# A change to a kernel

A Trainium2 kernel in Tile. Each change is traced through the code before it is run; then its result is given, and at the end why.

## The reference

~~~python
import jax, jax.numpy as jnp
from jax import lax
import numpy as np
D_MODEL = 1024
BATCH = 1
SEQ = 1024
DEPTH = 1
GRID_W = 64
N_ATT_HEADS = 8
ATT_HEAD_DIM = 64
D_ATT = N_ATT_HEADS * ATT_HEAD_DIM
WIN_H_MAX = 8
WIN_W = 16
Q_BLOCK_W = 16
KV_BLOCK_W = Q_BLOCK_W + WIN_W
N_COL_BLOCKS = GRID_W // Q_BLOCK_W
D_REC = D_MODEL
N_REC_BLOCKS = 16
REC_BLOCK = D_REC // N_REC_BLOCKS
CONV_W = 4
LRU_C = 8.0
N_DIR = 2
D_FF = 4 * D_MODEL
EPS = 1e-6
D_IN = 3 * D_ATT + 2 * D_REC + 2 * D_MODEL
SPLITS = [int(v) for v in np.cumsum([D_ATT, D_ATT, D_ATT, D_REC, D_REC, D_MODEL])]
kernel_name = "hybrid_natten_rglru_gated_encoder"
def rms_norm(x, g):
    x32 = x.astype(jnp.float32)
    y = x32 * lax.rsqrt(jnp.mean(x32 * x32, axis=-1, keepdims=True) + EPS)
    return (y * g.astype(jnp.float32)).astype(x.dtype)
def neighbourhood_attention(q, k, v, rpb):
    b, s, h, dh = q.shape
    rows = s // GRID_W
    kh = min(WIN_H_MAX, rows)
    r = np.arange(rows)
    row_start = np.clip(r - kh // 2, 0, rows - kh)
    row_idx = row_start[:, None] + np.arange(kh)[None, :]
    n = np.arange(N_COL_BLOCKS)
    col_start = np.clip(n * Q_BLOCK_W - WIN_W // 2, 0, GRID_W - KV_BLOCK_W)
    col_idx = col_start[:, None] + np.arange(KV_BLOCK_W)[None, :]
    qc = n[:, None] * Q_BLOCK_W + np.arange(Q_BLOCK_W)[None, :]
    win_start = np.clip(qc - WIN_W // 2, 0, GRID_W - WIN_W)
    kc = col_idx[:, None, :]
    valid = (kc >= win_start[..., None]) & (kc < win_start[..., None] + WIN_W)
    d_row = row_idx - r[:, None] + (WIN_H_MAX - 1)
    d_col = np.clip(kc - qc[..., None], -(WIN_W - 1), WIN_W - 1) + (WIN_W - 1)
    scale = ATT_HEAD_DIM ** -0.5
    q_blk = (q * scale).reshape(b, rows, N_COL_BLOCKS, Q_BLOCK_W, h, dh).transpose(0, 4, 1, 2, 3, 5)
    k_grid = k.reshape(b, rows, GRID_W, h, dh).transpose(0, 3, 1, 2, 4)
    v_grid = v.reshape(b, rows, GRID_W, h, dh).transpose(0, 3, 1, 2, 4)
    ri = row_idx[:, None, :, None]
    ci = col_idx[None, :, None, :]
    kg = k_grid[:, :, ri, ci]
    vg = v_grid[:, :, ri, ci]
    scores = jnp.einsum('bhrnqd,bhrnikd->bhrnqik', q_blk, kg).astype(jnp.float32)
    bias = rpb.astype(jnp.float32)[:, d_row[:, None, None, :, None], d_col[None, :, :, None, :]]
    scores = scores + bias[None]
    scores = jnp.where(valid[:, :, None, :], scores, -1e30)
    probs = jax.nn.softmax(scores, axis=(-2, -1)).astype(v.dtype)
    out = jnp.einsum('bhrnqik,bhrnikd->bhrnqd', probs, vg)
    return out.transpose(0, 2, 3, 4, 1, 5).reshape(b, s, h * dh)
def centred_depthwise_conv(u, w, bias):
    s = u.shape[1]
    left = CONV_W // 2
    right = CONV_W - 1 - left
    up = jnp.pad(u, ((0, 0), (left, right), (0, 0)))
    out = bias
    for j in range(CONV_W):
        out = out + up[:, j:j + s] * w[j]
    return out
def block_diag_linear(u, w, b):
    bsz, s, c = u.shape
    ub = u.reshape(bsz, s, N_REC_BLOCKS, REC_BLOCK)
    return jnp.einsum('bsnc,ncd->bsnd', ub, w).reshape(bsz, s, c) + b
def rg_lru(u, w_a, b_a, w_i, b_i, lam, reverse):
    r_gate = jax.nn.sigmoid(block_diag_linear(u, w_a, b_a)).astype(jnp.float32)
    i_gate = jax.nn.sigmoid(block_diag_linear(u, w_i, b_i))
    log_a = -LRU_C * r_gate * jax.nn.softplus(-lam.astype(jnp.float32))
    a = jnp.exp(log_a)
    mult = jnp.sqrt(jnp.maximum(-jnp.expm1(2.0 * log_a), 0.0))
    bx = mult * (i_gate * u).astype(jnp.float32)
    def combine(c1, c2):
        a1, b1 = c1
        a2, b2 = c2
        return a1 * a2, a2 * b1 + b2
    _, h = lax.associative_scan(combine, (a, bx), axis=1, reverse=reverse)
    return h.astype(u.dtype)
def setup_inputs(seed: int = 0) -> dict:
    key = jax.random.key(seed)
    ks = jax.random.split(key, 20)
    f32 = jnp.float32
    nrm = lambda k, shape, fan_in: jax.random.normal(k, shape, f32) * (fan_in ** -0.5)
    x = jax.random.normal(ks[0], (BATCH, SEQ, D_MODEL), f32)
    ln1_g = 1.0 + 0.05 * jax.random.normal(ks[1], (DEPTH, D_MODEL), f32)
    w_in = nrm(ks[2], (DEPTH, D_MODEL, D_IN), D_MODEL)
    b_in = 0.02 * jax.random.normal(ks[3], (DEPTH, D_IN), f32)
    rpb = 0.02 * jax.random.normal(ks[4], (DEPTH, N_ATT_HEADS, 2 * WIN_H_MAX - 1, 2 * WIN_W - 1), f32)
    w_att_o = nrm(ks[5], (DEPTH, D_ATT, D_MODEL), D_ATT)
    conv_w = nrm(ks[6], (DEPTH, CONV_W, D_REC), CONV_W)
    conv_b = 0.02 * jax.random.normal(ks[7], (DEPTH, D_REC), f32)
    w_rg_a = nrm(ks[8], (DEPTH, N_DIR, N_REC_BLOCKS, REC_BLOCK, REC_BLOCK), REC_BLOCK)
    b_rg_a = 0.02 * jax.random.normal(ks[9], (DEPTH, N_DIR, D_REC), f32)
    w_rg_i = nrm(ks[10], (DEPTH, N_DIR, N_REC_BLOCKS, REC_BLOCK, REC_BLOCK), REC_BLOCK)
    b_rg_i = 0.02 * jax.random.normal(ks[11], (DEPTH, N_DIR, D_REC), f32)
    a_c = jax.random.uniform(ks[12], (DEPTH, N_DIR, D_REC), f32, 0.9, 0.999)
    a0 = a_c ** (1.0 / LRU_C)
    lru_lambda = jnp.log(a0) - jnp.log1p(-a0)
    w_rec_o = nrm(ks[13], (DEPTH, D_REC, D_MODEL), D_REC)
    w_out = nrm(ks[14], (DEPTH, D_MODEL, D_MODEL), D_MODEL)
    ln2_g = 1.0 + 0.05 * jax.random.normal(ks[15], (DEPTH, D_MODEL), f32)
    w_ff1 = nrm(ks[16], (DEPTH, D_MODEL, D_FF), D_MODEL)
    w_ff2 = nrm(ks[17], (DEPTH, D_FF, D_MODEL), D_FF)
    lnf_g = 1.0 + 0.05 * jax.random.normal(ks[18], (D_MODEL,), f32)
    return {"x": x, "ln1_g": ln1_g, "w_in": w_in, "b_in": b_in, "rpb": rpb,
            "w_att_o": w_att_o, "conv_w": conv_w, "conv_b": conv_b,
            "w_rg_a": w_rg_a, "b_rg_a": b_rg_a, "w_rg_i": w_rg_i, "b_rg_i": b_rg_i,
            "lru_lambda": lru_lambda, "w_rec_o": w_rec_o, "w_out": w_out,
            "ln2_g": ln2_g, "w_ff1": w_ff1, "w_ff2": w_ff2, "lnf_g": lnf_g}
def reference(x, ln1_g, w_in, b_in, rpb, w_att_o, conv_w, conv_b, w_rg_a, b_rg_a,
              w_rg_i, b_rg_i, lru_lambda, w_rec_o, w_out, ln2_g, w_ff1, w_ff2, lnf_g):
    b, s, _ = x.shape
    for l in range(DEPTH):
        h = rms_norm(x, ln1_g[l])
        z = h @ w_in[l] + b_in[l]
        q, k, v, u, y_branch, g_att, g_rec = jnp.split(z, SPLITS, axis=-1)
        q = q.reshape(b, s, N_ATT_HEADS, ATT_HEAD_DIM)
        k = k.reshape(b, s, N_ATT_HEADS, ATT_HEAD_DIM)
        v = v.reshape(b, s, N_ATT_HEADS, ATT_HEAD_DIM)
        y_att = neighbourhood_attention(q, k, v, rpb[l]) @ w_att_o[l]
        u = centred_depthwise_conv(u, conv_w[l], conv_b[l])
        h_fwd = rg_lru(u, w_rg_a[l, 0], b_rg_a[l, 0], w_rg_i[l, 0], b_rg_i[l, 0], lru_lambda[l, 0], False)
        h_bwd = rg_lru(u, w_rg_a[l, 1], b_rg_a[l, 1], w_rg_i[l, 1], b_rg_i[l, 1], lru_lambda[l, 1], True)
        y_rec = ((h_fwd + h_bwd) * jax.nn.gelu(y_branch)) @ w_rec_o[l]
        mixed = jax.nn.sigmoid(g_att) * y_att + jax.nn.sigmoid(g_rec) * y_rec
        x = x + mixed @ w_out[l]
        h2 = rms_norm(x, ln2_g[l])
        x = x + jnp.square(jax.nn.relu(h2 @ w_ff1[l])) @ w_ff2[l]
    return rms_norm(x, lnf_g)
_drawn_inputs = setup_inputs
def setup_inputs(seed=0):
    import zlib
    import numpy as np
    out = dict(_drawn_inputs(seed))
    spreads = {}
    factors = {'rpb': 37.053, 'b_rg_a': 34.065, 'b_rg_i': 25.203}
    for name, (base, spread) in spreads.items():
        noise = np.random.default_rng([zlib.crc32(name.encode()), seed]).standard_normal(out[name].shape)
        drawn = base * np.exp(spread * noise) if base else spread * noise
        out[name] = __import__('jax').numpy.asarray(drawn.astype(out[name].dtype))
    for name, factor in factors.items():
        out[name] = (out[name] * factor).astype(out[name].dtype)
    return out
~~~

## The kernel

This version passes the check below. Parts that the changes do not touch are left out, as marked.

~~~python
import numpy as np
import concourse.bass as bass
from concourse import mybir
F32 = mybir.dt.float32
F32R = mybir.dt.float32r
AF = mybir.ActivationFunctionType
ALU = mybir.AluOpType
AX = mybir.AxisListType
P = 128
S = 1024
D = 1024
KD = 8
# ... lines 13 to 17 left out
NSLOT = 51
NW = 9
# ... lines 20 to 27 left out
COL_START = [0, 8, 24, 32]
BASE = [0, 4]
class VT:
    def __init__(self, name, shape, dt, tag):
        self.name, self.shape, self.dt, self.tag = name, tuple(shape), dt, tag
        self.writes, self.reads, self.ops, self.acc = [], [], set(), []
        self.real = None
        self.slot = None
    def view(self):
        return VA(self, (), tuple((0, n) for n in self.shape), tuple(range(len(self.shape))))
    def __getitem__(self, key):
        return self.view()[key]
    def rearrange(self, *a, **k):
        return self.view().rearrange(*a, **k)
class VA:
    def __init__(self, base, chain, box, dims):
        self.base, self.chain, self.box, self.dims = base, chain, box, dims
    def __getitem__(self, key):
# ... lines 46 to 48 left out
        if dims is not None:
            box, nd = list(box), []
            for i, d in enumerate(dims):
                k = key[i] if i < len(key) else slice(None)
                lo, hi = box[d]
                if isinstance(k, int):
                    box[d] = (lo + k, lo + k + 1)
                else:
                    if k.step is None or k.step == 1:
                        a, b, _ = k.indices(hi - lo)
                        box[d] = (lo + a, lo + b)
                    nd.append(d)
            box, dims = tuple(box), tuple(nd)
        return VA(self.base, self.chain + (("i", key),), box, dims)
    def rearrange(self, pat, **kw):
        return VA(self.base, self.chain + (("r", pat, kw),), self.box, None)
    def real(self):
        v = self.base.real
# ... lines 67 to 69 left out
    def free(self):
        n = 1
        for lo, hi in self.box[1:]:
            n *= hi - lo
# ... lines 74 to 76 left out
SETS = {"Sigmoid": ("sig",), "Tanh": ("sig", "exp", "gelu"), "Exp": ("exp",), "Sqrt": ("sqrt",),
        "Gelu_apprx_tanh": ("gelu",)}
class Op:
    __slots__ = ("eng", "meth", "args", "kw", "pos", "idx", "preds", "npred", "succ", "cost", "alloc", "sets",
                 "start", "end", "ready", "tiles", "bytes", "why", "sim")
class Plan:
    def __init__(self, slots):
# ... lines 84 to 86 left out
        self.late, self.rlate, self.gated = 1e9, 2, False
    def engine(self, name):
        return _Eng(self, name)
    def add(self, eng, meth, args, kw):
        op = Op()
        op.eng, op.meth, op.pos, op.idx = eng, meth, self.pos - self.boost, len(self.ops)
        args = [a.view() if isinstance(a, VT) else a for a in args]
        kw = {k: (a.view() if isinstance(a, VT) else a) for k, a in kw.items()}
        op.args, op.kw = args, kw
        out = kw.get("out", args[0] if args else None)
        wr = [v for v in (out, kw.get("accum_out")) if isinstance(v, VA)]
        rd = [v for v in list(args) + list(kw.values()) if isinstance(v, VA) and all(v is not w for w in wr)]
        op.preds, op.alloc, op.succ = {}, [], []
        op.why = ""
        for v in rd + wr:
            if v.base.tag in ("pm", "pa"):
                for o in v.base.acc:
                    if o.eng != eng:
                        op.preds[o.idx] = 1
                v.base.acc.append(op)
        for v in rd:
            for o, b in v.base.writes:
                if _hit(b, v.box):
                    op.preds[o.idx] = 1
            v.base.reads.append((op, v.box))
            v.base.ops.add(op.idx)
        for v in wr:
            t = v.base
            if not t.ops:
                op.alloc.append(t)
                t.first = op.idx
                if t.tag == "t":
                    self.talloc.append(op.idx)
                elif t.tag not in "scd":
                    if t.tag in self.last_alloc:
                        op.preds.setdefault(self.last_alloc[t.tag], 0)
                    self.last_alloc[t.tag] = op.idx
            for o, b in t.writes:
                if _hit(b, v.box):
                    op.preds[o.idx] = 1
            for o, b in t.reads:
                if o is not op and _hit(b, v.box):
                    op.preds[o.idx] = 1
            t.writes = [(o, b) for o, b in t.writes if not all(x[0] >= y[0] and x[1] <= y[1]
                                                              for x, y in zip(b, v.box))]
            t.writes.append((op, v.box))
            t.ops.add(op.idx)
        op.preds.pop(op.idx, None)
        if eng == "pe":
# ... lines 136 to 142 stand in the diff
        op.sets = None
        n = wr[0].free() if wr else 0
        psum = any(v.base.tag in ("pm", "pa") for v in rd)
        aps = sum(1 for k in ("scale", "bias") if isinstance(kw.get(k), VA))
        if eng == "pe":
            f32 = isinstance(args[1], VA) and args[1].base.dt == F32
            op.cost = (n * 0.84 if meth == "transpose" else (52 if wr[0].box[0][0] else n * 1.68) if f32 else n * 0.417) + 2.6
        elif eng == "act":
            op.cost = n / 1.2 + (50 if psum else 94) + (93 if aps else 0) + (93 if "accum_out" in kw else 0)
            fn = args[2].name if hasattr(args[2], "name") else str(args[2]).split(".")[-1]
            op.sets = SETS.get(fn)
            if op.sets:
                if self.last_tab is not None:
                    op.preds.setdefault(self.last_tab, 0)
                self.last_tab = op.idx
        elif eng == "dve":
            two = meth in ("tensor_copy", "tensor_scalar") and not psum
            aps = sum(1 for a in args[2:] if isinstance(a, VA) and a.free() == 1)
# ... lines 161 to 163 left out
        elif eng == "pool":
# ... lines 165 to 168 left out
        if meth == "dma_start":
            v = (wr + rd)[0]
# ... lines 171 to 174 left out
    def solve(self):
# ... lines 176 to 185 left out
        engs = ("pe", "act", "dve", "pool", "sp")
# ... lines 187 to 192 left out
        dma = [0.0]
# ... lines 194 to 199 left out
        def retry():
            while wait:
# ... lines 202 to 204 left out
                for _, i in todo:
# ... lines 206 to 208 left out
        def admit(op):
            for t in op.alloc:
                if t.slot is None:
# ... lines 212 to 216 left out
                    elif not free[t.tag]:
# ... lines 218 to 235 left out
        while done < len(ops):
# ... lines 237 to 249 left out
            if best is None:
                raise RuntimeError("no order: slots exhausted " + str([(k, v.pos, v.eng, v.meth) for k, v in parked.items()]) + str([(ops[i].pos, ops[i].eng, ops[i].meth, [t.name for t in ops[i].alloc]) for _, i in wait][:8]) + str(sorted({(t.name, left[id(t)]) for o in ops for t in o.tiles if t.tag == "t" and t.slot is not None and left[id(t)] > 0})) + str(ops[self.talloc[tnext[0]]].pos))
# ... lines 252 to 306 left out
def emit(tc, x, prm, wst, wv, wg, watt, wrec, wout, wff1, wff2, tb, bv, lnf, out):
    nc = tc.nc
    from contextlib import ExitStack
    plan = Plan({"t": NSLOT - NW, "w": NW, "s": 48, "pm": 2, "pa": 4, "c": 64, "d": 72})
    pe, act, dve, pool, sp = [plan.engine(e) for e in ("pe", "act", "dve", "pool", "sp")]
    with ExitStack() as ctx:
        uid = [0]
        def nm(s):
            uid[0] += 1
            return f"{s}_{uid[0]}"
        def T(name, dt=F32, shape=(P, 1024)):
            return VT(nm(name), shape, dt, "t")
        def C(name, shape):
            return VT(nm(name), shape, F32, "c")
        def s1(name):
            return VT(nm(name), (P, 1), F32, "s")
        def Dr(name):
            return VT(nm(name), (P, 1024), F32, "d")
        def PM():
            return VT(nm("pm"), (P, 1024), F32, "pm")
        def PA():
            return VT(nm("pa"), (P, 512), F32, "pa")
# ... lines 329 to 333 left out
        def SD(pos, fn, boost=0.0):
            side.append((pos, len(side), fn, boost))
        class Obj:
            pass
        def split(dst_hi, dst_lo, src):
            act.activation(dst_hi, src, AF.Copy)
            dve.tensor_sub(dst_lo, src, dst_hi)
        def wjob(src, shape, use, lead=(22.0, 9.3, 9.0), on_dve=False, tag="w", stag="w"):
            o = Obj()
            def dma():
                o.st = VT(nm("ws"), shape, F32, stag)
                sp.dma_start(o.st, src)
            def hi():
                o.hi = VT(nm("wh"), shape, F32R, tag)
                if on_dve:
                    dve.tensor_copy(o.hi, o.st)
                else:
                    act.activation(o.hi, o.st, AF.Copy)
            def lo():
                o.lo = VT(nm("wl"), shape, F32R, tag)
                dve.tensor_sub(o.lo, o.st, o.hi)
            SD(use - lead[0], dma)
            SD(use - lead[1], hi, 8.0)
            SD(use - lead[2], lo, 8.0)
            return o
# ... lines 359 to 361 left out
        epst = C("epst", [P, 1])
# ... lines 363 to 374 left out
        def softplus():
            lam = pr[:, PC["lam"]:PC["lam"] + 16]
            t0 = C("sp0", [P, 16])
# ... lines 378 to 397 left out
        def rstd_chain(ss, s):
            a = s1("na")
            r = s1("nr")
            u = s1("nu")
            dve.tensor_scalar(a, ss, 1.0 / D, EPS, ALU.mult, ALU.add)
            dve.reciprocal(r, s)
            dve.tensor_scalar(u, r, r, a, ALU.mult, ALU.mult)
            dve.tensor_scalar(u, u, -0.5, 1.5, ALU.mult, ALU.add)
            dve.tensor_mul(r, r, u)
            return r
# ... lines 408 to 436 left out
        def ob_put(dst, src, c0, u):
            cs = slice(u * P, (u + 1) * P)
# ... lines 439 to 454 left out
        def put_D(F, t, ob):
            a, b = F[t], F[t - 4]
            lo, hi = slice(0, 4), slice(4, 8)
# ... lines 458 to 464 left out
        def pjob(o, srcs, p0, p1):
            def dma(j):
                st = VT(nm("ws"), (P, 8, P), F32, "w")
                setattr(o, "w%d" % j, st)
                sp.dma_start(st, srcs[j])
# ... lines 470 to 484 left out
            def sp_(src, nh, nl):
                h, l = T("sh", F32R, (P, 8, P)), T("sl", F32R, (P, 8, P))
                setattr(o, nh, h)
                setattr(o, nl, l)
                split(h, l, getattr(o, src))
# ... lines 490 to 508 left out
        def prod(o, a, ob, b, bank, ev, boost=5.0):
            h = Obj()
            for kk in range(2):
                def run(kk=kk):
                    if kk == 0:
                        h.ps = VT(nm("pm"), (P, 512), F32, "pm") if bank else PA()
                    hi, lo = o.lhs[a]()
                    for k in (2 * kk, 2 * kk + 1):
                        bh, bl = ob[b]["h"][kk][:, k % 2, :], ob[b]["l"][kk][:, k % 2, :]
                        pe.matmul(h.ps, hi[:, k, :], bh, start=(k == 0), stop=False)
                        pe.matmul(h.ps, hi[:, k, :], bl, start=False, stop=False)
                        pe.matmul(h.ps, lo[:, k, :], bh, start=False, stop=(k == 3))
                last = M(run)
            SD(last + 0.1, lambda: ev(o, h.ps), boost)
        lft, rgt = slice(0, 512), slice(512, 1024)
# ... lines 524 to 545 left out
        def pairs(srcs, stores, ob, pre):
            ps_ = []
            for st in stores:
                o = Obj()
                o.r0, o.store = None, st
                ps_.append(o)
            st = here()
            for i in range(pre):
                pjob(ps_[i], srcs[i], st + 4 * i, st + 4 * pre + 10 * i)
            for i0 in range(0, pre, 2):
                g = ps_[i0:min(i0 + 2, pre)]
                for o in g:
                    prod(o, "A11", ob, "B11", 1, ev1, 30.0)
                for o in g:
                    prod(o, "A12", ob, "B21", 1, ev2, 30.0)
            for i, o in enumerate(ps_):
                if i >= pre:
                    pjob(o, srcs[i], here(), here() + 2)
                    prod(o, "A11", ob, "B11", 1, ev1, 10.0)
                prod(o, "S2", ob, "T2", 0, ev6)
                if i >= pre:
                    prod(o, "A12", ob, "B21", 1, ev2)
                prod(o, "S3", ob, "T3", 0, ev7)
                prod(o, "A22", ob, "T4", 0, ev4)
                prod(o, "S1", ob, "T1", 0, ev5)
                prod(o, "S4", ob, "B22", 0, ev3)
        def here():
            return len(main)
# ... lines 574 to 593 left out
        for i in range(4):
            o = Obj()
            wvj.append(o)
            def dma(i=i, o=o):
                o.st = T("ws", F32, (P, 2, 512))
                sp.dma_start(o.st, wv[i])
            def sp_(i=i, o=o):
                o.hi = T("wh", F32R, (P, 2, 512))
                o.lo = T("wl", F32R, (P, 2, 512))
                if i in WD:
                    dve.tensor_copy(o.hi, o.st)
                else:
                    act.activation(o.hi, o.st, AF.Copy)
                dve.tensor_sub(o.lo, o.st, o.hi)
# ... lines 608 to 616 left out
        def put_0(t):
            F1[t] = T("F", F32, (P, 8, P))
            cs = slice(t * P, (t + 1) * P)
            for b in range(2):
                pt = PA()
                ks = range(4 * b, 4 * b + 4)
# ... lines 623 to 655 left out
        for t in range(8):
            def vq(t=t, o=Obj()):
                def run(q):
                    if q == 0:
                        o.ps = PM()
                    ps = o.ps[:, :512]
                    w = wvj[q]
                    for p, wp in (("h", "hi"), ("h", "lo"), ("l", "hi")):
                        for k in (2 * q, 2 * q + 1):
                            pe.matmul(ps, hT.at(p, k, t * P, P), getattr(w, wp)[:, k % 2, :],
                                      start=(k == 0 and p + wp == "hhi"), stop=(k == 7 and p == "l"))
                    if q == 3:
                        if t % 2 == 0:
                            vsb[t // 2] = T("v", F32, (P, 2, 512))
                        dve.tensor_add(vsb[t // 2][:, t % 2, :], ps, bvb)
                        if t % 2 == 0:
                            vd[t // 2] = VT(nm("vd"), (4, P, 512), F32, "d")
                        for n in range(4):
                            for rr in range(2):
                                p0 = rr * 64 + COL_START[n]
                                r0 = (2 * (t % 2) + rr) * 32
                                sp.dma_start(vd[t // 2][n, r0:r0 + 32, :], vsb[t // 2][p0:p0 + 32, t % 2, :])
# ... lines 678 to 698 left out
        def tprod(w, objs, kk=KD, wsel=None):
            o = Obj()
            for k in range(kk):
                def run(k=k):
                    if k == 0:
                        o.ps = PM()
                    wh = w.hi if wsel is None else w.hi[:, wsel]
                    wl = w.lo if wsel is None else w.lo[:, wsel]
                    for b in range(2):
                        c = slice(b * 512, (b + 1) * 512)
                        pe.matmul(o.ps[:, c], wh[:, k, :], objs.at("h", k, b * 512, 512), start=(k == 0), stop=False)
                    for b in range(2):
                        c = slice(b * 512, (b + 1) * 512)
                        pe.matmul(o.ps[:, c], wh[:, k, :], objs.at("l", k, b * 512, 512), start=False, stop=False)
                    for b in range(2):
                        c = slice(b * 512, (b + 1) * 512)
                        pe.matmul(o.ps[:, c], wl[:, k, :], objs.at("h", k, b * 512, 512), start=False, stop=(k == kk - 1))
                o.last = M(run)
            return o
        qs, kh, kl = [None] * 4, [None] * 4, [None] * 4
# ... lines 719 to 766 left out
        tiles = []
# ... lines 768 to 803 left out
        def a_av(o):
# ... lines 805 to 813 left out
            if o.n == 3:
# ... lines 815 to 819 left out
                if o.hd == 1 and o.hf == 1:
                    attd[o.m] = Dr("attd")
                    sp.dma_start(attd[o.m], att[o.m])
        nt = len(tiles)
        for s in range(nt):
            o = tiles[s]
            if o.n == 0:
# ... lines 827 to 829 left out
                else:
                    SD(tiles[s - 8].pos + 3.6, lambda h=h, hf=o.hf: b_load(h, hf))
            SD(o.pos, lambda o=o: a_qk(o))
            nxt = [tiles[s + d].pos if s + d < nt else tiles[-1].pos + (s + d - nt + 1) for d in range(4)]
            SD(nxt[1] + 0.1, lambda o=o: a_norm(o))
            SD(nxt[2] + 0.2, lambda o=o: a_tr(o))
            SD(nxt[3] + 0.3, lambda o=o: a_av(o))
        rec = [None] * 8
        wgj = [None] * 4
        us, ys = {}, {}
        def utask(j):
            w = wjob(wst[8 + j], (P, 8, P), here(), (20.0, 14.0, 13.7), True)
            us[j] = tprod(w, hT)
        def ytask(j):
            w = wjob(wst[16 + j], (P, 8, P), here(), (20.0, 14.0, 13.7), True)
            ys[j] = o = tprod(w, hT)
            def ev():
                o.y = T("y")
                dve.tensor_scalar(o.y, o.ps, col("by", j), None, ALU.add)
            SD(o.last + 0.1, ev, 30.0)
        for j in range(8):
            if j == 0:
                utask(0)
            U = us[j].last - 7
# ... lines 854 to 857 left out
            if j % 2 == 0:
                wgj[j // 2] = wjob(wg[j // 2], (P, 2, 4, P), U + 11, (22.0, 6.3, 6.0), True)
            R = Obj()
            base = U + 7.1
            def at(us, fn, base=base):
                SD(base + us / 1.6, fn)
            def uev(R=R, ou=ou, j=j):
                R.u = T("u")
                act.activation(R.u, ou.ps, AF.Identity, bias=col("bu", j), scale=1.0)
            def conv(R=R, j=j):
                R.uc = T("uc")
                u = R.u
                dve.tensor_scalar(R.uc, u, col("cw", 16 + j), col("cb", j), ALU.mult, ALU.add)
                for jj, sh in ((0, -2), (1, -1), (3, 1)):
                    if sh < 0:
                        d_, s_ = slice(-sh, S), slice(0, S + sh)
                    else:
                        d_, s_ = slice(0, S - sh), slice(sh, S)
                    dve.scalar_tensor_tensor(R.uc[:, d_], u[:, s_], col("cw", jj * 8 + j), R.uc[:, d_],
                                             ALU.mult, ALU.add)
            def ucs(R=R):
                R.hi = T("uh", F32R)
                R.lo = T("ul", F32R)
                dve.tensor_copy(R.hi, R.uc)
                dve.tensor_sub(R.lo, R.uc, R.hi)
            R.g = {}
            def gate_pe(ty, d, R=R, j=j):
                w = wgj[j // 2]
                wh = w.hi[:, j % 2, ty * 2 + d, :]
                wl = w.lo[:, j % 2, ty * 2 + d, :]
                pss = R.g[ty, d] = [PA(), PA()]
                for b in range(2):
                    pe.matmul(pss[b], wh, R.hi[:, b * 512:(b + 1) * 512], start=True, stop=False)
                for b in range(2):
                    pe.matmul(pss[b], wh, R.lo[:, b * 512:(b + 1) * 512], start=False, stop=False)
                for b in range(2):
                    pe.matmul(pss[b], wl, R.hi[:, b * 512:(b + 1) * 512], start=False, stop=True)
            def gate_act(ty, d, R=R, j=j):
                pss = R.g[ty, d]
                g = R.g[ty, d] = T("g")
                for b in range(2):
                    act.activation(g[:, b * 512:(b + 1) * 512], pss[b], AF.Sigmoid,
                                   bias=col("ba" if ty == 0 else "bi", d * 8 + j), scale=1.0)
            def tanh(d, R=R, j=j):
# ... lines 902 to 908 stand in the diff
                R.sq[d] = T("sq")
                act.activation(R.sq[d], R.g[0, d], AF.Square)
            def m2(d, R=R):
                dve.scalar_tensor_tensor(R.th[d], R.sq[d], 1.0, R.th[d], ALU.add, ALU.mult)
            def sqrt(d, R=R):
                act.activation(R.th[d], R.th[d], AF.Sqrt)
            def gelu(R=R, oy=oy, j=j):
                R.ge = oy.y
                act.activation(R.ge, oy.y, AF.Gelu_apprx_tanh)
            def scan(d, R=R):
                bx = R.g[1, d]
                dve.tensor_mul(bx, bx, R.th[d])
                st = slice(None) if d == 0 else slice(None, None, -1)
# ... lines 922 to 928 stand in the diff
            SD(base, uev, 30.0)
            at(1.0, conv)
            at(5.0, ucs)
            for gi, (ty, d) in enumerate(((0, 0), (1, 0), (0, 1), (1, 1))):
                at(7.5 + 2.5 * gi, lambda ty=ty, d=d, f=gate_pe: f(ty, d))
                at(9.3 + 2.5 * gi, lambda ty=ty, d=d, f=gate_act: f(ty, d))
            at(13.0, lambda f=iu: f(0))
            at(17.8, lambda f=iu: f(1))
            at(17.9, lambda f=tanh: f(0))
            at(18.0, lambda f=tanh: f(1))
            at(20.0, lambda f=exp: f(0))
            at(20.1, lambda f=exp: f(1))
            at(22.5, lambda f=sq: f(0))
            at(22.6, lambda f=sq: f(1))
            SD(max(base + 26.0 / 1.6, oy.last + 0.6), gelu)
# ... lines 944 to 950 left out
            SD(max(base + 36 / 1.6, oy.last + 1.5), rmul)
        RE = here()
        aT = [Obj() for _ in range(4)]
        def att_load(k):
            att[k] = T("att")
            sp.dma_start(att[k], attd[k])
        def att_split(k):
            aT[k].hi = T("ah", F32R)
            aT[k].lo = T("al", F32R)
            plan.gated = True
            split(aT[k].hi, aT[k].lo, att[k])
            plan.gated = False
        mt, sg = [None] * 8, [None] * 8
        def g_load(lst, c):
            lst[c % 8] = T("g")
            sp.dma_start(lst[c % 8], gd[c])
        for j in range(8):
            if j == 0:
                for k in range(4):
                    SD(here() - 20 + 2 * k, lambda k=k: att_load(k))
                    SD(here() - 11 + 2 * k, lambda k=k: att_split(k))
            if j % 2 == 0:
                wa = wjob(watt[j // 2], (P, 2, 4, P), here(), (22.0, 10.3, 10.0), True)
            SD(here() - 6, lambda j=j: g_load(mt, j))
# ... lines 975 to 977 left out
            SD(o.last + 0.1, evya, 30.0)
        RO = here()
        rT = [Obj() for _ in range(8)]
        def rec_split(k):
            rT[k].hi = T("rh", F32R)
            rT[k].lo = T("rl", F32R)
            plan.gated = True
            split(rT[k].hi, rT[k].lo, rec[k])
            plan.gated = False
# ... lines 987 to 991 left out
        for j in range(8):
            w = wjob(wrec[j], (P, 8, P), here())
            SD(here() - 6, lambda j=j: g_load(sg, 8 + j))
            o = tprod(w, Full(rT))
            def evyr(o=o, j=j):
                dve.tensor_mul(sg[j], o.ps, sg[j])
                dve.tensor_add(mt[j], sg[j], mt[j])
                for b in range(2):
                    split(mx.at("h", j, b * 512, 512), mx.at("l", j, b * 512, 512), mt[j][:, b * 512:(b + 1) * 512])
            SD(o.last + 0.1, evyr, 30.0)
        x1 = [None] * 8
        x1d = [None] * 8
        WO = here()
        wo = [[None] * 4 for _ in range(2)]
        for c in range(2):
            for q in range(4):
                if c == 0:
                    wo[c][q] = wjob(wout[c, q], (P, 2, 512), WO, (16.0 - 2 * q, 8.3 - 2 * q, 8.0 - 2 * q))
                else:
                    wo[c][q] = wjob(wout[c, q], (P, 2, 512), WO + 16, (16.0 - 2 * q, 12.3 - 2 * q, 12.0 - 2 * q),
                                    tag="t", stag="t")
        def load_x1(t):
            x1[t] = T("x1")
            sp.dma_start(x1[t], x[t * P:(t + 1) * P, :])
        def wo_run(c, t, ks, o):
            if ks[0] == 0:
                o.ps = PA()
            for k in ks:
                lh = mx.at("h", k, t * P, P)
                ll = mx.at("l", k, t * P, P)
                w = wo[c][k // 2]
                pe.matmul(o.ps, lh, w.hi[:, k % 2, :], start=(k == 0), stop=False)
                pe.matmul(o.ps, lh, w.lo[:, k % 2, :], start=False, stop=False)
                pe.matmul(o.ps, ll, w.hi[:, k % 2, :], start=False, stop=(k == 7))
        def wo_ev(c, t, o):
            cs = slice(c * 512, (c + 1) * 512)
            dve.tensor_add(x1[t][:, cs], o.ps, x1[t][:, cs])
        def norm2_a(t, o):
            o.ss = s1("ss")
            o.h = T("h2")
            act.activation(o.h, x1[t], AF.Square, accum_out=o.ss)
            o.s = s1("ns")
            act.activation(o.s, o.ss, AF.Sqrt, bias=epst, scale=1.0 / D)
        def norm2_b(t, o):
            r = rstd_chain(o.ss, o.s)
            dve.tensor_scalar(o.h, x1[t], r, None, ALU.mult)
            x1d[t] = Dr("x1d")
            sp.dma_start(x1d[t], x1[t])
        F2_ = [None] * 8
        ob2 = {}
        def ob_alloc(names):
            for n in names:
                ob2[n] = ob_new(n)
        def put_O(t):
            a, b, u = F2_[t], F2_[t - 4], t - 4
            ob_put(ob2["T2"], a, 4, u)
            ob_put(ob2["T1"], b, 0, u)
            ob_put(ob2["T3"], a, 0, u)
            ob_put(ob2["T4"], b, 4, u)
# ... lines 1051 to 1053 left out
        def ln2(t, i):
            oo = Obj()
# ... lines 1056 to 1059 left out
            if t == 0:
                SD(i + LT + 0.05, lambda: ob_alloc(("B11", "B21")))
            if t < 4:
                SD(i + LT + 0.1, lambda: (ob_put(ob2["B11"], F2_[t], 0, t), ob_put(ob2["B21"], F2_[t], 4, t)))
                return
            if t == 4:
                SD(i + LT + 0.05, lambda: ob_alloc(("B22",)))
                SD(WO + 64, lambda: ob_alloc(("T2", "T1", "T3", "T4")))
            SD(i + LT + 0.1, lambda: put_D(F2_, t, ob2), bo)
            SD(max(i + LT + 0.2, WO + 64.1), lambda: put_O(t), LO)
        LT, LB, LO = 4.8, 25.0, 0.0
        for tg in range(2):
            ts_ = range(tg * 4, tg * 4 + 4)
            os_ = {(c, t): Obj() for t in ts_ for c in range(2)}
            if tg == 0:
                for t in ts_:
                    for ks in ((0, 1), (2, 3), (4, 5)):
                        M(lambda t=t, ks=ks, o=os_[0, t]: wo_run(0, t, ks, o))
                for t in ts_:
                    i = M(lambda t=t, o=os_[0, t]: wo_run(0, t, (6, 7), o))
                    SD(i + 0.1, lambda t=t, o=os_[0, t]: wo_ev(0, t, o))
                order = [(1, t) for t in ts_]
            else:
                order = [(c, t) for t in ts_ for c in range(2)]
            for c, t in order:
                for ks in ((0, 1), (2, 3), (4, 5), (6, 7)):
                    i = M(lambda c=c, t=t, ks=ks, o=os_[c, t]: wo_run(c, t, ks, o))
# ... lines 1087 to 1169 stand in the diff
            plan.pos, plan.boost = p, boost
            fn()
        plan.late = WO
        plan.total = plan.solve()
        pools = {}
        for tag, n in plan.slots.items():
            if tag == "c":
                pools[tag] = ctx.enter_context(tc.tile_pool(name="cp", bufs=1))
            elif tag == "d":
                pools[tag] = ctx.enter_context(tc.tile_pool(name="dp", bufs=1, space=bass.MemoryType.DRAM))
            elif tag in ("pm", "pa"):
                pools[tag] = ctx.enter_context(tc.tile_pool(name=tag, bufs=1, space=bass.MemoryType.PSUM))
            else:
                pools[tag] = ctx.enter_context(tc.tile_pool(name=tag + "p", bufs=1))
        ctx.enter_context(tc.manual_schedule())
        def make(t):
            return pools[t.tag].tile(list(t.shape), t.dt, tag=f"{t.tag}{t.slot}", name=t.name)
        plan.issue(nc, make)
def pack(inp):
# ... lines 1189 to 1198 left out
    def stat(w):
        k, m = w.shape[0] // P, w.shape[1] // P
# ... lines 1201 to 1204 left out
    for ty, nme in enumerate(("w_rg_a", "w_rg_i")):
# ... lines 1206 to 1215 left out
    wff1 = f(stat(inp["w_ff1"][0]))
    wff2 = f(inp["w_ff2"][0])
    rpb = inp["rpb"][0]
    tb = np.full((8, 2, 2, 8, 16, 2, 12, 32), NEG, np.float32)
    for r in range(16):
# ... lines 1221 to 1223 left out
        for n in range(4):
            for c in range(16):
                qc = 16 * n + c
                ws = min(max(qc - 8, 0), 48)
                k0 = ws - COL_START[n]
                e0 = ws - qc + 15
                tb[:, hf, n // 2, r8, c, n % 2, i0:i0 + 8, k0:k0 + 16] = rpb[:, d0:d0 + 8, e0:e0 + 16]
    tb = f(tb.reshape(8, 2, 2, P, 2, 384))
    return {"x": f(inp["x"][0]), "prm": prm, "wst": wst, "wv": wv, "wg": wg, "watt": watt, "wrec": wrec,
            "wout": wout, "wff1": wff1, "wff2": wff2, "tb": tb, "bv": f(b_in[1024:1536]), "lnf": f(inp["lnf_g"])}
def kernel(**inputs):
# ... lines 1235 to 1241 left out
    for name, a in arrs.items():
        arrays[f"in_{name}_dram"] = a
        args.append(nc.dram_tensor(f"in_{name}_dram", a.shape, mybir.dt.from_np(a.dtype), kind="ExternalInput").ap())
    args.append(nc.dram_tensor("out_0_dram", (S, D), F32, kind="ExternalOutput").ap())
# ... lines 1246 to 1249 left out
~~~

## The check

Each version is built for the chip and then run in the instruction-level simulator with its race detector on. The run must end, and the outputs must be finite and agree with the reference within bounds. A version can fail by a data race, a semaphore race, a deadlock, NaN or inf, wrong values, a read of memory that it has not written, or a refusal by the build. The simulator fills memory that was never written with NaN and refuses most reads of bytes that still belong to an earlier tile. Tile gives a tile its slot at its first write; tiles of one tag take their slots in the order in which the code first writes them, while other ready work may be reordered; a deadlock over slots is found when the kernel is built.

## Change 1, to the kernel above

~~~diff
--- before.py
+++ after.py
@@ -136,7 +136,7 @@
             self.mark = op.idx
         elif (eng == "sp" or meth == "memset" or self.gated) and self.mark is not None:
             op.preds.setdefault(self.mark, 0)
-        op.tiles = {v.base for v in rd + wr}
+        op.tiles = list(dict.fromkeys(v.base for v in rd + wr))
         for t in op.tiles:
             if t.first != op.idx:
                 op.preds.setdefault(t.first, 0)
@@ -902,7 +902,7 @@
                 R.th[d] = T("th")
                 act.activation(R.th[d], R.g[0, d], AF.Tanh, scale=spp[:, d * 8 + j:d * 8 + j + 1])
             def iu(d, R=R):
-                pool.tensor_tensor(R.g[1, d], R.g[1, d], R.uc, ALU.mult)
+                dve.tensor_tensor(R.g[1, d], R.g[1, d], R.uc, ALU.mult)
             def exp(d, R=R, j=j):
                 act.activation(R.g[0, d], R.g[0, d], AF.Exp, scale=spn[:, d * 8 + j:d * 8 + j + 1])
             def sq(d, R=R):
@@ -922,7 +922,7 @@
                 dve.tensor_tensor_scan(bx[:, st], R.g[0, d][:, st], bx[:, st], 0.0, ALU.mult, ALU.add)
             def hsum(R=R, j=j):
                 rec[j] = R.g[1, 0]
-                pool.tensor_tensor(rec[j], R.g[1, 0], R.g[1, 1], ALU.add)
+                dve.tensor_tensor(rec[j], R.g[1, 0], R.g[1, 1], ALU.add)
             def rmul(R=R, j=j):
                 dve.tensor_mul(rec[j], rec[j], R.ge)
             R.th, R.sq = {}, {}
@@ -1087,83 +1087,195 @@
                 SD(i + 0.1, lambda c=c, t=t, o=os_[c, t]: wo_ev(c, t, o), 30.0)
                 if c == 1:
                     ln2(t, i)
-        rd = [None] * 32
+        ra, rb, r12, r34 = [[None] * 8 for _ in range(4)]
         def ff_store(i):
+            q, par = i // 2, i % 2
+            o = Obj()
+            def keep(lst, shape, src):
+                if par == 0:
+                    lst[q] = VT(nm("rd"), shape, F32, "d")
+                sp.dma_start(lst[q][:, :, par, :] if len(shape) == 4 else lst[q][:, par, :], src)
             def store(r, half):
-                c = 2 * i + half
                 act.activation(r, r, AF.Relu)
                 act.activation(r, r, AF.Square)
-                rd[c] = Dr("rd")
-                sp.dma_start(rd[c], r)
+                if half == 1:
+                    o.r1 = r
+                    keep(rb, (P, 2, 2, 512), r.rearrange("p (a b) -> p a b", a=2))
+                    return
+                keep(ra, (P, 2, 512), r[:, lft])
+                a, b = T("ra", F32, (P, 2, 512)), T("rb", F32, (P, 2, 512))
+                dve.tensor_add(a[:, 0], r[:, rgt], o.r1[:, rgt])
+                dve.tensor_sub(a[:, 1], a[:, 0], r[:, lft])
+                keep(r12, (P, 2, 2, 512), a)
+                dve.tensor_sub(b[:, 0], r[:, lft], r[:, rgt])
+                dve.tensor_sub(b[:, 1], o.r1[:, lft], a[:, 1])
+                keep(r34, (P, 2, 2, 512), b)
             return store
-        pairs([(wff1[2 * i], wff1[2 * i + 1]) for i in range(16)], [ff_store(i) for i in range(16)], ob2, 4)
-        rr = [Obj() for _ in range(32)]
-        w2 = [None] * 32
+        def hid(i):
+            return 4 * (i // 2) + i % 2
+        pairs([(wff1[hid(i)], wff1[hid(i) + 2]) for i in range(16)], [ff_store(i) for i in range(16)], ob2, 4)
+        acc = {p: [None, None] for p in range(1, 8)}
+        def A(p, tt):
+            return acc[p][tt // 2][:, tt % 2, :]
+        def acc_load(p, t0, cs):
+            for h in range(2):
+                acc[p][h] = T("acc", F32, (P, 2, 512))
+                for e in range(2):
+                    sp.dma_start(acc[p][h][:, e, :], x1d[t0 + 2 * h + e][:, cs])
+        F2 = here()
+        SD(F2 - 2, lambda: acc_load(2, 0, lft))
+        SD(F2 + 6, lambda: acc_load(3, 0, rgt))
+        SD(F2 + 22, lambda: acc_load(7, 4, rgt))
+        SD(F2 + 30, lambda: acc_load(4, 4, lft))
+        def acc_sub():
+            for h in range(2):
+                dve.tensor_sub(acc[4][h], acc[4][h], acc[7][h])
+        SD(F2 + 36, acc_sub)
+        RS = {1: lambda q: ra[q], 2: lambda q: rb[q][:, 0], 4: lambda q: rb[q][:, 1], 5: lambda q: r12[q][:, 0],
+              6: lambda q: r12[q][:, 1], 7: lambda q: r34[q][:, 0], 3: lambda q: r34[q][:, 1]}
+        WB = {1: "B11", 2: "B21", 3: "B22", 4: "T4", 5: "T1", 6: "T2", 7: "T3"}
         fin = Obj()
-        F2 = here()
-        x2 = [None] * 8
-        def reload(t):
-            x2[t] = T("x2")
-            sp.dma_start(x2[t], x1d[t])
-        for t in range(8):
-            SD(F2 - 4 + t, lambda t=t: reload(t))
-        def rjob(k, use, lead):
-            o = rr[k]
-            def dma():
-                o.st = VT(nm("rs"), (P, 1024), F32, "w")
-                sp.dma_start(o.st, rd[k])
-            def sp_():
-                o.hi, o.lo = T("fh", F32R), T("fl", F32R)
-                split(o.hi, o.lo, o.st)
-            SD(use - lead - 8, dma)
-            SD(use - lead, sp_, 8.0)
-        def ff2(ks, last):
+        def final(t, lh, rh, i):
+            o = Obj()
+            def sq(half):
+                if half == 0:
+                    o.h = T("fo")
+                    o.ss = [s1("ss"), s1("ss")]
+                act.activation(o.h[:, (lft, rgt)[half]], (lh, rh)[half](), AF.Square, accum_out=o.ss[half])
+            def root():
+                o.s, o.sum = s1("ns"), s1("ss")
+                dve.tensor_add(o.sum, o.ss[0], o.ss[1])
+                act.activation(o.s, o.sum, AF.Sqrt, bias=epst, scale=1.0 / D)
+                r = rstd_chain(o.sum, o.s)
+                for half in range(2):
+                    cs = (lft, rgt)[half]
+                    dve.scalar_tensor_tensor(o.h[:, cs], (lh, rh)[half](), r, fin.g[:, cs], ALU.mult, ALU.mult)
+                    sp.dma_start(out[t * P:(t + 1) * P, cs], o.h[:, cs])
+            return sq, root
+        def ff2(qs, first, last):
             st = here()
-            nk = len(ks)
-            for q, k in enumerate(ks):
-                ld = (nk - q) * 3.0
-                w2[k] = wjob(wff2[k * P:(k + 1) * P, :], (P, 1024), st, (ld + 9.5, ld + 1.5, ld + 1.2), tag="t")
-                rjob(k, st, ld)
-            for t in range(8):
-                for c in range(2):
-                    def run(t=t, c=c):
-                        ps = PA()
-                        cs = slice(c * 512, (c + 1) * 512)
-                        for q in range(nk):
-                            k = ks[q]
-                            lh = rr[k].hi[:, t * P:(t + 1) * P]
-                            ll = rr[k].lo[:, t * P:(t + 1) * P]
-                            pe.matmul(ps, lh, w2[k].hi[:, cs], start=(q == 0), stop=False)
-                            pe.matmul(ps, lh, w2[k].lo[:, cs], start=False, stop=False)
-                            pe.matmul(ps, ll, w2[k].hi[:, cs], start=False, stop=(q == nk - 1))
-                        dve.tensor_add(x2[t][:, cs], ps, x2[t][:, cs])
+            W = {q: {} for q in qs}
+            nq = len(qs)
+            X = {}
+            order = [1, 6, 7, 5, 4] if last else [1, 2, 3, 5, 7, 6, 4]
+            def wload(q, b):
+                k0, cs = (4 * q if b in ("B11", "B12") else 4 * q + 2), (lft if b in ("B11", "B21") else rgt)
+                W[q][b] = T("w2", F32, (P, 2, 512))
+                sp.dma_start(W[q][b], wff2[k0 * P:(k0 + 2) * P, cs].rearrange("(k p) n -> p k n", p=P))
+            def comb(q, n):
+                w = W[q]
+                if n == "T1":
+                    w[n] = w["B11"]
+                    dve.tensor_sub(w[n], w["B12"], w["B11"])
+                elif n == "T3":
+                    w[n] = w["B12"]
+                    dve.tensor_sub(w[n], w["B22"], w["B12"])
+                elif n == "T2":
+                    w[n] = T("w2", F32, (P, 2, 512)) if last else w["B22"]
+                    dve.tensor_sub(w[n], w["B22"], w["T1"])
+                else:
+                    w[n] = w["T2"] if last else w["B21"]
+                    dve.tensor_sub(w[n], w["B21"], w["T2"])
+            def gate(fn):
+                def run():
+                    plan.gated = True
+                    fn()
+                    plan.gated = False
+                return run
+            def rload(p, q):
+                X[p, q] = o = Obj()
+                o.st = VT(nm("rs"), (P, 2, 512), F32, "w")
+                sp.dma_start(o.st, RS[p](q))
+            def rsplit(p, q):
+                o = X[p, q]
+                o.rh, o.rl = T("rh", F32R, (P, 2, 512)), T("rl", F32R, (P, 2, 512))
+                split(o.rh, o.rl, o.st)
+            def wsplit(p, q):
+                o = X[p, q]
+                o.wh, o.wl = T("wh", F32R, (P, 2, 512)), T("wl", F32R, (P, 2, 512))
+                split(o.wh, o.wl, W[q][WB[p]])
+            for pi, p in enumerate(order + ([2, 3] if last else [])):
+                for qi, q in enumerate(qs):
+                    use = st + 4 * nq * pi - 4 * (nq - 1 - qi)
+                    SD(use - RL, lambda p=p, q=q: rload(p, q))
+                    SD(use - WL, gate(lambda p=p, q=q: wsplit(p, q)))
+                    SD(use - WL + 0.6, gate(lambda p=p, q=q: rsplit(p, q)))
+                    nxt = {1: "T1", 3: "T2", 2: None, 5: None, 7: None, 6: "T4", 4: None}[p]
+                    if last:
+                        nxt = {1: "T2", 6: "T4"}.get(p)
+                    if p == 1:
+                        for e, b in enumerate(("B11", "B12", "B21", "B22")):
+                            SD(use - WLD + 1.5 * e, lambda q=q, b=b: wload(q, b))
+                        SD(use - WL + 0.3, gate(lambda q=q: comb(q, "T1")))
+                        SD(use - WL + 2.3, gate(lambda q=q: comb(q, "T3")))
+                        if last:
+                            SD(use - WL + 2.5, gate(lambda q=q: comb(q, "T2")))
+                    if p == (6 if last else 3):
+                        if not last:
+                            SD(use - WL + 0.3, gate(lambda q=q: comb(q, "T2")))
+                            SD(use - WL + 3.3, gate(lambda q=q: comb(q, "T4")))
+                        else:
+                            SD(use - WL + 0.3, gate(lambda q=q: comb(q, "T4")))
+            def tile(p, tt, ev):
+                h = Obj()
+                for qi, q in enumerate(qs):
+                    def run(qi=qi, q=q):
+                        if qi == 0:
+                            h.ps = PA()
+                        o = X[p, q]
+                        ts = slice(tt * P, (tt + 1) * P)
+                        for c in range(2):
+                            f, l = qi == 0 and c == 0, qi == nq - 1 and c == 1
+                            pe.matmul(h.ps, o.rh[:, c, ts], o.wh[:, c, :], start=f, stop=False)
+                            pe.matmul(h.ps, o.rh[:, c, ts], o.wl[:, c, :], start=False, stop=False)
+                            pe.matmul(h.ps, o.rl[:, c, ts], o.wh[:, c, :], start=False, stop=l)
                     i = M(run)
-                if last:
-                    o = Obj()
-                    def final_a(t=t, o=o):
-                        o.ss = s1("ss")
-                        o.h = T("fo")
-                        act.activation(o.h, x2[t], AF.Square, accum_out=o.ss)
-                        o.s = s1("ns")
-                        act.activation(o.s, o.ss, AF.Sqrt, bias=epst, scale=1.0 / D)
-                    def final_b(t=t, o=o):
-                        r = rstd_chain(o.ss, o.s)
-                        for c in range(2):
-                            cs = slice(c * 512, (c + 1) * 512)
-                            dve.scalar_tensor_tensor(o.h[:, cs], x2[t][:, cs], r, fin.g[:, cs], ALU.mult, ALU.mult)
-                            sp.dma_start(out[t * P:(t + 1) * P, cs], o.h[:, cs])
-                    SD(i + 0.2, final_a)
-                    SD(i + 0.6, final_b)
+                SD(i + 0.1, lambda: ev(p, tt, h.ps), 5.0)
+                return i
+            def ev(p, tt, ps):
+                if first and p in (1, 5, 6):
+                    if tt % 2 == 0:
+                        acc[p][tt // 2] = T("acc", F32, (P, 2, 512))
+                    act.activation(A(p, tt), ps, AF.Copy)
+                    return
+                dve.tensor_add(A(p, tt), ps, A(p, tt))
+            def add(p, q, tt):
+                dve.tensor_add(A(p, tt), A(p, tt), A(q, tt))
+            for p in order:
+                for tt in range(4):
+                    i = tile(p, tt, ev)
+                    if last:
+                        if p == 1:
+                            SD(i + 10, lambda tt=tt: add(2, 1, tt))
+                        if p == 6:
+                            SD(i + 0.2, lambda tt=tt: add(6, 1, tt))
+                        if p == 7:
+                            SD(i + 0.2, lambda tt=tt: add(7, 6, tt))
+                        if p == 5:
+                            SD(i + 0.2, lambda tt=tt: (add(6, 5, tt), add(5, 7, tt)))
+                            SD(i + 4, lambda tt=tt: add(3, 6, tt))
+                        if p == 4:
+                            sq, root = final(4 + tt, lambda tt=tt: A(4, tt), lambda tt=tt: A(5, tt), i)
+                            SD(i + 0.2, lambda tt=tt: add(4, 7, tt))
+                            SD(i + 0.3, lambda f=sq: (f(0), f(1)))
+                            SD(i + 1.5, root)
+            if last:
+                for tt in range(4):
+                    sq, root = final(tt, lambda tt=tt: A(2, tt), lambda tt=tt: A(3, tt), i)
+                    i = tile(2, tt, ev)
+                    SD(i + 0.2, lambda f=sq: f(0), 5.0)
+                    i = tile(3, tt, ev)
+                    SD(i + 0.2, lambda f=sq: f(1), 5.0)
+                    SD(i + 0.6, root, 5.0)
         def load_lnf():
             fin.g = T("lnf")
             sp.dma_start(fin.g, lnf.unsqueeze(0).broadcast_to((P, D)))
-        k0 = 0
-        GR = [2] * 14 + [4]
-        for gi, n in enumerate(GR):
+        RL, WL, WLD = 18, 9, 22
+        GR = [[0, 1], [2, 3], [4, 5], [6, 7]]
+        for gi, cps in enumerate(GR):
             if gi == len(GR) - 1:
-                SD(here() - 8, load_lnf)
-            ff2(list(range(k0, k0 + n)), gi == len(GR) - 1)
-            k0 += n
+                SD(here() + 16, load_lnf)
+            ff2(cps, gi == 0, gi == len(GR) - 1)
         items = [(float(i), -1, fn, 0.0) for i, fn in enumerate(main)] + side
         items.sort(key=lambda z: (z[0], z[1]))
         for p, _, fn, boost in items:
~~~

### Trace

1. Hunks in order.
- `op.tiles`: a set becomes an ordered, de-duplicated list. Only the planner's accounting is touched.
- `iu`: an in-place multiply on `R.g[1, d]` moves from `pool` to `dve`.
- `hsum`: an in-place add on `R.g[1, 0]` moves from `pool` to `dve`.
- `ff_store`: hidden chunks are regrouped by `hid`. The sums for a seven-product scheme are written to DRAM tiles `ra`, `rb`, `r12`, `r34` (tag "d"), using new "t" tiles `a` and `b`.
- FF2: seven accumulators `acc[p]` (two "t" tiles each), residual loads from `x1d`, `acc_sub`, weight combinations in place, "w" staging, `PA` banks, and a new final norm.

2. `op.tiles`. `dict.fromkeys` over `VT` objects, which define no equality, keeps one entry per tile. The members are the same as in the set, so this changes at most an iteration order. Closed.

3. `iu` and `hsum`. Are the operands legal on the new engine? `R.g[1, d]` and `R.uc` are SBUF F32 [128,1024] tiles, written by `gate_act` and `conv`. All start at partition 0, so the Trainium skill's vector hang condition (two SBUF inputs starting in different quadrants) is not met. `add` records each read and write box, so the writers precede. `hsum` writes exactly the elements it reads at equal offsets. Closed.

4. `ff_store`. Which rows does pair i produce? i=0 gives `hid`=0, sources 0 and 2; i=1 gives 1 and 3; i=2 gives 4 and 6; i=15 gives 29 and 31. So with q=i//2, half 0 fills chunks 4q and 4q+1, and half 1 fills 4q+2 and 4q+3. `wload` uses `k0 = 4*q` for B11 and B12, and 4q+2 for B21 and B22, which matches.

5. Which half is stored first? `o.r1` must be set by half 1 before half 0 reads it. The callers `ev1` to `ev7` are left out. `pairs` runs A22·T4 and S1·T1, which complete the second row block, before S4·B22, which completes the first. The printed order agrees with half 1 first, though the calls themselves are unseen.

6. Stored values. Write A11=r lft, A21=r rgt, A12=r1 lft, A22=r1 rgt. Then `a[:,0]`=A21+A22=S1, `a[:,1]`=S1−A11=S2, `b[:,0]`=A11−A21=S3, `b[:,1]`=A12−S2=S4. `RS` maps 1→A11, 2→A12, 4→A22, 5→S1, 6→S2, 7→S3, 3→S4. The destination `lst[q][:, :, par, :]` is (P,2,512), as is each source; `ra` uses (P,512) on both sides. Four lists of 8 tiles replace 32 `Dr("rd")` tiles, so the count of "d" tiles is unchanged.

7. Weight combinations, groups 0 to 2. `wsplit(1,q)` at use−9 reads B11. T1 at use−8.7 overwrites the B11 tile with B12−B11. T3 at use−6.7 overwrites the B12 tile with B22−B12. For p=3, B22 is split at use−9, then T2=B22−T1 goes into the B22 tile, then T4=B21−T2 into the B21 tile. B21 was split for p=2 eight positions earlier. Each name is split before its tile is overwritten. In the last group T2 gets a tile of its own and T4 replaces it after `wsplit(6,q)`; B21 and B22 survive for the closing p=2 and p=3. Closed.

8. Algebra. With T4=B21−T2 the results are C11=P1+P2, C12=P1+P6+P5+P3, C21=P1+P6+P7+P4, C22=P1+P6+P7+P5. The last group's adds form acc2+=acc1, acc6+=acc1, acc7+=acc6, then acc6+=acc5, acc5+=acc7, acc3+=acc6 and acc4+=acc7, each after the `ev` it needs. These agree.

9. Residual. acc2 starts from x1[0:4,lft], acc3 from x1[0:4,rgt], acc7 from x1[4:8,rgt], acc4 from x1[4:8,lft]. Since acc7 enters both C21 and C22, acc4 must have only the initial acc7, the bare x1 rgt, subtracted. That is `dve.tensor_sub(acc[4][h], acc[4][h], acc[7][h])`, queued with `SD(F2 + 36, acc_sub)`. Does it run before P7 is added to acc7?

10. Positions in group 0: nq=2, and each product takes 4 tiles × 2 runs = 8 `M` entries. No `M` lies between `F2 = here()` and the group's `st`. The order is `[1, 2, 3, 5, 7, 6, 4]`: p1 at F2+0..7, p2 8..15, p3 16..23, p5 24..31, p7 32..39, p6 40..47, p4 48..55.
`M` returns the index of its entry, as `U = us[j].last - 7` shows for eight entries. So `SD(i + 0.1, lambda: ev(p, tt, h.ps), 5.0)` puts ev(7,0) at F2+33.1, ev(7,1) at F2+35.1, ev(7,2) at F2+37.1 and ev(7,3) at F2+39.1.

11. Does the boost of 5.0 or the scheduler change this? `items.sort(key=lambda z: (z[0], z[1]))` sorts on the unboosted position, and the functions run in that order. The boost only changes `op.pos`. Inside `add`, a reader takes each earlier overlapping writer as a predecessor (`op.preds[o.idx] = 1`). So `acc_sub` for h=0, emitted after ev(7,0) and ev(7,1), must read acc[7][0] with both products already in it. For h=1 it precedes ev(7,2) and ev(7,3), and is correct.

12. Result: for tt=0 and 1, acc4 = x1 lft − x1 rgt − P7(group 0). Adding acc7 at the end leaves C21 without group 0's P7. Output token tiles 4 and 5 lose that product in columns 0 to 511, and the final norm then spreads the error over their rows. Nothing later restores it: later groups only add their own P7 and P4. P7 of group 0 sums 512 hidden rows of S3·T3, with weights near 1/64 and squared-ReLU values of order one. That is several tenths per element, of the order of x1 itself. The values stay finite.

13. Remaining places. acc2, acc3, acc7 and acc4 are loaded at F2−2, +6, +22 and +30, before their first `ev` at 9.1, 17.1, 33.1 and 49.1. acc1, acc5 and acc6 are first written by `AF.Copy` in group 0. Each `PA` tile holds one 512-column group with a single start and stop. `load_lnf` precedes `root`. The "t" load is about 14 accumulators, 8 weight tiles and the splits against 42 slots; the solver's parking lines are left out, so a dead end there is possible but not shown.

14. Weighing. The missing P7 follows on every schedule, because the dependence records the wrong emission order faithfully. A slot dead end would be met earlier, at the build, but nothing printed shows one. No race arises, since Tile adds the waits for the accesses that it sees. The forecast is a run that ends with finite but wrong outputs.

Verdict before the run: it gives wrong values (chance of passing: 6 in 100).

### Result

The version gave wrong values.

~~~text
output 0 (1, 1024, 1024): relative error 1.651e-01 (under 2e-2 is asked for); farthest at (0, 592, 13): 2.6912319660186768 for 0.5512680411338806
~~~

## Trying a fix

Step 11 found it: row 592 lies in token tile 4 and column 13 in `lft`, inside the region named in step 12. `acc_sub` at F2+36 must instead fall after the load at F2+30 and before ev(7,0) at F2+33.1; moving it preserves the scheme.

~~~diff
--- before.py
+++ after.py
@@ -1131,5 +1131,5 @@
             for h in range(2):
                 dve.tensor_sub(acc[4][h], acc[4][h], acc[7][h])
-        SD(F2 + 36, acc_sub)
+        SD(F2 + 32, acc_sub)
         RS = {1: lambda q: ra[q], 2: lambda q: rb[q][:, 0], 4: lambda q: rb[q][:, 1], 5: lambda q: r12[q][:, 0],
               6: lambda q: r12[q][:, 1], 7: lambda q: r34[q][:, 0], 3: lambda q: r34[q][:, 1]}
~~~

At F2+32 both halves of acc7 hold only the residual, so P7 cancels nowhere. The lost product has variance near 0.6 on one eighth of the outputs, against roughly 2.8 in the normalised rows, which predicts about 0.17 and leaves little room for a second fault. No tile is added. The planner's order may shift slightly, but the code first writes its tiles in the same order, so a dead end is unlikely. Chance of passing: 94 in 100.

The patched version passed the check.

The pass confirms that moving the one queued line to F2+32 restores the values; the patched version was not run on a chip. The patch cures the fault by emission order alone and gives up no part of the change. The forecast's variances, 0.6 and 2.8, are estimates that the run did not measure. The 2.8 can only stand for the rows before the final norm, since that norm brings the mean square of each row to about 1. The other hunks passed only together, and no second place to mend shows.

## Why change 1 failed

A correction that subtracts an accumulator's initial value, and reads that value from the accumulator itself, must be emitted before the first product is added to that accumulator. The recorded dependences keep whatever order the code emits, so they cannot restore the intended one. Before the change each `x2[t]` took its residual once and only had products added, so no such moment existed. The wrong sums are arithmetic fixed in the instruction stream, so a chip would give them too (not run).

The trace in hindsight. The forecast was right. Steps 10 and 11 decided it: 33.1 and 35.1 against 36, with emission following the unboosted position. Recounted, those numbers hold, as do the `hid` values of step 4, the loads against 9.1, 17.1, 33.1 and 49.1, and the 14 accumulators and 42 slots of step 13.

Step 5 rested on the left-out callers `ev1` to `ev7`. Steps 10 and 11, and with them the patch, also rest on `M` and `_hit`, whose definitions are left out; both runs agree with the reading given of them. Step 13 left open a slot dead end because the parking lines are not printed; the run reached its outputs, so none occurred. The size in step 12, "several tenths per element", was an estimate. The patched version passed with only one timing line changed, which also supports the combinations of steps 6 to 8.

To carry over. When a change to a schedule sorted by position corrects an accumulator by subtracting another's initial value, compute both positions and check that the subtraction is emitted before the first product enters the other accumulator, tile by tile.
